# A change to a kernel

A Trainium2 kernel in raw Bass. Each change is traced through the code before it is run; then its result is given, and at the end why.

## The inputs

From the reference program:

~~~python
D_MODEL = 1024
BATCH = 1
SEQ = 256
DEPTH = 2
GRID_W = 64
CTX_LEN = 256
N_EVEN = (DEPTH + 1) // 2
N_ODD = DEPTH // 2
EPS = 1e-6
ROPE_HEAD_DIM = 64
ROPE_FREQS = ROPE_HEAD_DIM // 4
ROPE_BASE = 10000.0
SC_WIDTH = D_MODEL // 2
DA_HEADS = 4
DA_HEAD_DIM = ROPE_HEAD_DIM
DA_V_DIM = 2 * DA_HEAD_DIM
DA_QK_WIDTH = DA_HEADS * 2 * DA_HEAD_DIM
DA_WIDTH = DA_HEADS * DA_V_DIM
Q_BLOCK = 128
EVEN_SPLITS = (SC_WIDTH, 2 * SC_WIDTH, 3 * SC_WIDTH, 3 * SC_WIDTH + DA_QK_WIDTH, 3 * SC_WIDTH + 2 * DA_QK_WIDTH)
EVEN_IN = 3 * SC_WIDTH + 2 * DA_QK_WIDTH + DA_WIDTH
EVEN_OUT = SC_WIDTH + DA_WIDTH
POOL_WINDOWS = (2, 4, 8, 16)
POOL_RADII = tuple(w // 2 for w in POOL_WINDOWS)
POOL_GROUPS = 4
POOL_WIDTH = D_MODEL // 2
POOL_GROUP_DIM = POOL_WIDTH // POOL_GROUPS
RET_HEADS = 4
RET_QK_DIM = ROPE_HEAD_DIM
RET_V_DIM = 2 * RET_QK_DIM
RET_QK_WIDTH = RET_HEADS * RET_QK_DIM
RET_WIDTH = RET_HEADS * RET_V_DIM
RET_CHUNK = 128
ODD_OUT = POOL_WIDTH + RET_WIDTH
CHUNK = 64
def setup_inputs(seed=0):
    out = dict(first_inputs(seed))
    for name, value in second_inputs(seed + 1).items():
        if name != "x":
            out[name + "_2"] = value
    return out
def setup_inputs(seed=0):
    import zlib
    import numpy as np
    out = dict(_drawn_inputs(seed))
    spreads = {}
    factors = {'da_q_norm': 8.0,
     'da_k_norm': 8.0,
     'da_lq1': 8.0,
     'da_lk1': 8.0,
     'da_lq2': 8.0,
     'da_lk2': 8.0,
     'da_subln_g': 5.304,
     'pool_scale': 5.709,
     'ret_gn_g': 8.0,
     'ffn_conv_b': 8.0,
     'gdn_norm_w_2': 8.0,
     'hgrn_lb_logits_2': 8.0,
     'hgrn_norm_w_2': 8.0,
     'gla_w_gk2_2': 3.185,
     'gla_b_gk_2': 8.0,
     'gla_norm_w_2': 22.282}
    for name, (base, spread) in spreads.items():
        noise = np.random.default_rng([zlib.crc32(name.encode()), seed]).standard_normal(out[name].shape)
        drawn = base * np.exp(spread * noise) if base else spread * noise
        out[name] = __import__('jax').numpy.asarray(drawn.astype(out[name].dtype))
    for name, factor in factors.items():
        out[name] = (out[name] * factor).astype(out[name].dtype)
    return out
~~~

## The kernel

This version passes the check below. Parts that the changes do not touch are left out, as marked.

~~~python
import math
from contextlib import ExitStack, contextmanager
import numpy as np
import concourse.bass as bass
from concourse import mybir
from concourse.alu_op_type import AluOpType as ALU
F32 = mybir.dt.float32
F32R = mybir.dt.float32r
U32 = mybir.dt.uint32
ACT = mybir.ActivationFunctionType
AX_X = mybir.AxisListType.X
P = 128
D = 1024
KC = D // P
T = 256
TC = T // P
FF = 2816
FC = FF // P
# ... lines 19 to 22 left out
SLOTS = 4
AHEAD = SLOTS - 1
PARTS = (8, 8, 6)
WIDE = 16
# ... lines 27 to 29 left out
HIDDEN_ORDER = list(range(3)) + [j for beside in HIDDEN_BESIDE for j in beside]
BANKS = 4
LEVELS = 7
SUB = 16
NSUB = P // SUB
FIRST_LEVEL = 4
MOD_TILES = 16
# ... lines 37 to 54 left out
def vector_columns():
    at, n = {}, 0
# ... lines 57 to 62 left out
        at[name] = n
# ... lines 64 to 67 left out
class Signal:
    def __init__(self, sem, ahead=0):
        self.sem, self.ahead, self.tally = sem, ahead, {}
# ... lines 71 to 75 left out
    def inc(self, by=1):
        self._of("sent")[1] += by
        return self.sem, by
    def sent(self):
        return self.sem, self._value("sent") + self.ahead
    def due(self, who, n=1):
        self._of(who)[1] += n
        return self.sem, self._value(who) + self.ahead
    def free(self, who, n=1):
        self._of(who)[1] += n
        return self.sem, self._value(who)
# ... lines 87 to 89 left out
def repeat(eng, trips, *counts):
    with eng.Fori(0, trips) as i:
        for s, who, per in counts:
            t = s._of(who)
            t[0], t[1], t[2], t[3] = t[0] + t[1], 0, i, per
        yield i
    for s, who, per in counts:
        t = s._of(who)
        assert t[1] == per, (who, t, per)
        t[0], t[1], t[2] = t[0] + per * trips, 0, None
def build(nc, a, out, stop=None):
    with ExitStack() as ctx:
# ... lines 102 to 106 left out
        def signal(name, ahead=0):
            s = Signal(ctx.enter_context(nc.semaphore(name)), ahead)
            signals.append(s)
            return s
# ... lines 111 to 115 left out
        X = sb("X", [P, KC, 2 * T])
# ... lines 117 to 120 left out
        W = sb("W", [P, 8, 512])
        VC, NV = vector_columns()
        vec = sb("vec", [P, NV])
# ... lines 124 to 134 left out
        small = sb("small", [P, 160])
# ... lines 136 to 141 left out
        Fs = sb("Fs", [P, 24, 2 * T], F32R)
# ... lines 143 to 157 left out
        gb = psum("gb", [P, BANKS, 512])
        mb = psum("mb", [P, 4, 512])
# ... lines 160 to 180 left out
        lo_ready = signal("lo_ready")
        gemm_out = signal("gemm_out")
        gemm_taken = signal("gemm_taken", BANKS)
        dve_step = signal("dve_step")
# ... lines 185 to 197 left out
        centred = signal("centred")
# ... lines 199 to 201 left out
        conv_done = signal("conv_done")
        silu_done = signal("silu_done")
# ... lines 204 to 218 left out
        gn_applied = signal("gn_applied")
# ... lines 220 to 273 left out
        gate_turned = signal("gate_turned")
        gate_hi = signal("gate_hi")
        gate_lo = signal("gate_lo")
# ... lines 277 to 282 stand in the diff
        low_out = signal("low_out")
        block = ctx.enter_context(nc.Block())
        def vcol(name, i=0, n=1):
            return vec[:, VC[name] + i:VC[name] + i + n]
        plan = [("ev_in", 24, "split"), ("ev_out", 8, "split"), ("up0", 44, "split"),
                ("down0", WIDE + KC, "split"), ("od_in", 16, "split"), ("od_out", 8, "split"), ("up1", 44, "split"), ("down1", 24, "split")]
        for i, (mixer, n) in enumerate((("gdn0", 32), ("hgrn", 32), ("gla", 24), ("gdn1", 32))):
            plan += [(f"{mixer}_in", n, "split"), (f"{mixer}_out", 8, "split"), (f"up_2_{i}", 44, "split"), (f"down_2_{i}", 24, "split")]
# ... lines 291 to 301 left out
        DOWN_ASIDE = {22: SLOTS, 23: SLOTS + 1}
        aside_of.update({first_of[f"down_2_{i}"] + t: w for i in range(4) if f"down_2_{i}" in first_of for t, w in DOWN_ASIDE.items()})
        OUT_ASIDE = {4: SLOTS + 3, 5: SLOTS + 4, 6: SLOTS, 7: SLOTS + 1}
# ... lines 305 to 323 left out
        def _(sp):
            def mod_pair(g):
                sp.dma_start(mod_places[g], a["mod"].rearrange("(a m) p n -> m p a n", a=2)[g]).then_inc(*mod_first[g].inc(16))
            sp.dma_start(vec[:, :], a["vec"]).then_inc(*vec_in.inc(16))
            mod_pair(0)
            mod_pair(1)
            for g in range(2, KC):
                if g < 6:
                    rows = slice(2 * (g - 2), 2 * (g - 1))
                    sp.dma_start(X[:, rows, :], a["x"][:, rows, :]).then_inc(*x_in[g - 2].inc(16))
                mod_pair(g)
            start = 0
            for name, first, n, kind in [(name, *run, kind) for name, n, kind in plan for run in ORDER.get(name, ((0, n),))]:
                down = name.startswith("down")
                src = a[name]
                def load(chunk, part, slot, after):
# ... lines 340 to 342 left out
                    of = src[chunk] if isinstance(chunk, int) else src[bass.ds(chunk, 1)].rearrange("a p n -> p (a n)")
                    sp.dma_start(raw[:, slot, 0:blocks, :].rearrange("p k n -> p (k n)"),
                                 of[:, part * KC * P:(part * KC + blocks) * P]).then_inc(loaded[slot].sem, 16)
# ... lines 346 to 349 left out
                if name == "down0":
                    for t in range(n):
                        by, count = used(start + t - SLOTS)
                        sp.wait_ge(by.sem, count)
                        if t < WIDE:
                            to, of = raw[:, t % SLOTS], src[:, :, t * P:(t + 1) * P].rearrange("m p n -> p m n")
                        else:
                            to = raw[:, t % SLOTS, 0:FC - WIDE, :].rearrange("p k n -> p (k n)")
                            of = src[t - WIDE, :, WIDE * P:FC * P]
# ... lines 359 to 367 left out
                peel = 0 if start >= SLOTS and kinds[start - 1] == kinds[start] else per
# ... lines 369 to 386 left out
        def pool_levels(pool):
# ... lines 388 to 390 left out
            same, upper, part = (X[:, r, T + P:2 * T] for r in range(3))
# ... lines 392 to 441 left out
        class Ahead:
# ... lines 443 to 453 left out
            def skip(self, n):
                self.at += n
                self.left -= n
        ahead = {"act": Ahead(SLOTS), "dve": Ahead(AHEAD)}
# ... lines 458 to 466 left out
        def split_lo(dve, slot):
# ... lines 468 to 472 left out
            nc.vector.tensor_tensor(lo, raw[:, slot, 0:hi.shape[1]] if len(hi.shape) == 3 else like(raw[:, slot], hi), hi, ALU.subtract).then_inc(*lo_ready.inc())
        act_counts = ((hi_ready, "sent", BANKS), *((loaded[s], "act", 16) for s in range(SLOTS)), (gemm_out, "act", BANKS),
                      (gemm_taken, "act", BANKS))
        dve_counts = ((lo_ready, "sent", BANKS), (hi_ready, "dve", BANKS), (gemm_out, "dve", BANKS), (gemm_taken, "dve", BANKS))
        def act_tile(act, tiles=1, wait=False):
            for _ in range(tiles):
                here = gemm_out.due("act")
                if wait:
                    act.wait_ge(*here)
                split_hi(act, ahead["act"].next())
        def dve_tile(dve, tiles=1):
            for _ in range(tiles):
                split_lo(dve, ahead["dve"].next())
# ... lines 486 to 491 left out
        def pe_block(to, w_slot, k, x_hi, x_lo, start, stop):
            nc.tensor.matmul(to, weight_block(w_slot, 0, k), x_hi, start=start, stop=False)
            nc.tensor.matmul(to, weight_block(w_slot, 0, k), x_lo, start=False, stop=False)
            return nc.tensor.matmul(to, weight_block(w_slot, 1, k), x_hi, start=False, stop=stop)
        def rows_of(k, n):
            return Xs[:, k, 0:n], Xs[:, KC + k, 0:n]
        def pe_group(pe, first, n, ready, order=tuple(range(KC)), rows=rows_of):
            for u in range(first, first + AHEAD):
                pe.wait_ge(*lo_ready.due("pe"))
                pe.wait_ge(*gemm_taken.free("pe"))
            for k in order:
                ready(k)
                for u in range(first, first + AHEAD):
                    last = pe_block(gb[:, u % BANKS, 0:n], u % SLOTS, k, *rows(k, n), k == order[0], k == order[-1])
                    if k == order[-1]:
                        last.then_inc(*gemm_out.inc())
# ... lines 508 to 517 left out
        def pe_seq_group(pe, tiles, s, stats_at=None, last=()):
            for k in range(KC):
                pe.wait_ge(*h_ready.due("pe"))
                for u in tiles:
                    done = pe_block(gb[:, u, SEQ[s]], FIRST_ASIDE + u if u < AHEAD else u, k, Xs[:, k, SEQ[s]], Xs[:, KC + k, SEQ[s]], k == 0, k == KC - 1)
                    if k == KC - 1 and u in last:
# ... lines 524 to 530 stand in the diff
                for k in range(KC):
# ... lines 532 to 538 stand in the diff
                    pe.wait_ge(*lo_ready.due("pe"))
# ... lines 540 to 546 stand in the diff
                    for u in range(SLOTS):
                        tile(u)
        def pe_tokens(pe, tiles, n):
            with repeat(pe, tiles // SLOTS, (gemm_out, "sent", SLOTS), (gemm_taken, "pe", SLOTS), (lo_ready, "pe", SLOTS)):
                for u in range(0, SLOTS, 2):
                    pe.wait_ge(*lo_ready.due("pe", 2))
                    pe.wait_ge(*gemm_taken.free("pe", 2))
# ... lines 554 to 568 left out
        def pe_stats(pe, n, layer_norm):
# ... lines 570 to 573 left out
            if layer_norm:
                pe.wait_ge(*gemm_taken.seen("pe"))
                nc.tensor.matmul(mb[:, 2, 0:T], ones[:, :], X[:, KC - 1, 0:T], start=False, stop=True).then_inc(*mean_done.inc())
# ... lines 577 to 581 left out
        def pe_out(pe, n, ready, layer_norm=False, warm=5, order=tuple(range(KC)), rows=rows_of, aside={}):
            pe_group(pe, 0, n, ready, order, rows)
            for m in range(AHEAD, KC):
                pe.wait_ge(*lo_ready.due("pe"))
                pe.wait_ge(*gemm_taken.free("pe"))
                for k in range(KC):
                    last = pe_block(gb[:, m % BANKS, 0:n], aside.get(m, m % SLOTS), k, *rows(k, n), k == 0, k == KC - 1)
                last.then_inc(*gemm_out.inc())
            pe_stats(pe, n, layer_norm)
            pe_warm(pe, warm)
        def pe_out_by_seq(pe, ready, order):
            pe_group(pe, 0, 2 * T, ready, order, lambda k, n: mix_split(k))
            for m in range(AHEAD, KC):
                pe.wait_ge(*lo_ready.due("pe"))
                pe.wait_ge(*gemm_taken.free("pe"))
                cols = SEQ[0] if m in BY_SEQ else slice(0, 2 * T)
                for k in range(KC):
                    last = pe_block(gb[:, m % BANKS, cols], m % SLOTS, k, mix_split(k)[0][:, cols], mix_split(k)[1][:, cols], k == 0, k == KC - 1)
                last.then_inc(*(half_out if m in BY_SEQ else gemm_out).inc())
            for m in BY_SEQ:
                pe.wait_ge(*half_taken.due("pe"))
                for k in range(KC):
                    last = pe_block(gb[:, m % BANKS, SEQ[1]], m % SLOTS, k, mix_split(k)[0][:, SEQ[1]], mix_split(k)[1][:, SEQ[1]], k == 0, k == KC - 1)
# ... lines 605 to 612 stand in the diff
                    slot = aside.get(3 * m + part, (3 * m + part) % SLOTS)
                    pe.wait_ge(*lo_ready.due("pe"))
                    for b in range(blocks):
                        k = KC * part + b
                        if m == 0:
                            pe.wait_ge(*gemm_taken.seen("pe", 2 * FC + 1 - 2 * (k + 1)))
                        last = pe_block(gb[:, m % BANKS, 0:n], slot, b, hid[:, 0, k, :], hid[:, 1, k, :], k == 0, k == FC - 1)
                    last.then_inc(*gemm_out.inc())
            if stats:
                pe_stats(pe, stats, layer_norm)
                pe_warm(pe, warm)
# ... lines 624 to 628 left out
        def pe_ffn0(pe):
            pe_features(pe, 2 * FC, 2 * T, by_seq=True)
            for k in range(WIDE):
                pe.wait_ge(*lo_ready.due("pe"))
                at = HIDDEN_ORDER.index(k)
                pe.wait_ge(*hidden_ready.due("pe", at - HIDDEN_ORDER.index(k - 1) if k else 1))
# ... lines 635 to 639 left out
            pe.wait_ge(*hidden_ready.due("pe", FC - 1 - HIDDEN_ORDER.index(WIDE - 1)))
            for m in range(KC):
                pe.wait_ge(*lo_ready.due("pe"))
# ... lines 643 to 661 left out
        def dve_hidden(dve, k):
            dve.wait_ge(*hidden_hi_ready.due("dve"))
            nc.vector.tensor_tensor(Fs[:, k, :], Pj[:, k, :], hidden_hi(k), ALU.subtract).then_inc(*hidden_ready.inc())
# ... lines 665 to 685 left out
        def act_squares(act, n, tiles, beside=None):
            use_table(LN_EXP)
            for m in range(KC):
                last = m == KC - 1
                if last and tiles > 1:
                    act_tile(act)
                    for _ in range(2):
                        split_hi(act, ahead["act"].next())
                    gemm_out.due("act", 2)
                else:
                    act_tile(act, tiles - 1 if last else tiles)
# ... lines 697 to 699 left out
                nc.scalar.activation(squares_at(m, n) if m else sq_sum(n), X[:, m, 0:n], ACT.Square, scale=1 / 32).then_inc(*sq_ready.inc())
                if beside:
                    beside(m)
# ... lines 703 to 709 stand in the diff
            for m in range(KC):
                gemm_out.due("act")
                act.wait_ge(*gemm_taken.due("act"))
# ... lines 713 to 718 stand in the diff
        def act_seq_norm(act, layer, norm, beside_row, between=None):
            use_table(LN_EXP)
            for m in range(BY_SEQ[0]):
# ... lines 722 to 725 left out
                nc.scalar.activation(squares_at(m, 2 * T) if m else sq_sum(2 * T), X[:, m, :], ACT.Square, scale=1 / 32).then_inc(*sq_ready.inc())
            def square(m, s):
# ... lines 728 to 734 left out
                nc.scalar.activation(squares_at(m, 2 * T)[:, SEQ[s]], X[:, m, SEQ[s]], ACT.Square, scale=1 / 32).then_inc(*sq_ready.inc())
# ... lines 736 to 783 left out
        def dve_split(dve, src, k, n, sig):
            link(dve, nc.vector.tensor_copy(Xs[:, k, 0:n], src))
            nc.vector.tensor_tensor(Xs[:, KC + k, 0:n], src, Xs[:, k, 0:n], ALU.subtract).then_inc(*sig.inc())
        def dve_rms(dve, n):
            sum_done.due("dve_sum")
            dve.wait_ge(*rstd_ready.due("dve"))
            def norm(m):
                if m >= 4 and n > T:
                    dve.wait_ge(*h_ready.sent())
                nc.vector.tensor_tensor(normed_tile(m, n)[:, 0:n], X[:, m, 0:n], W[:, 3, 0:n], ALU.mult).then_inc(*normed.inc())
# ... lines 794 to 810 left out
        def dve_seq_norm(dve, part, layer, norm, mods_done, beside_row, beside=None, banks=None):
# ... lines 812 to 815 left out
            def sums(m, s):
# ... lines 817 to 820 left out
                if m == KC - 2:
                    dve.wait_ge(*sq_added.sent())
                    nc.vector.memset(small[:, 156:157], 0.0).then_inc(*sums_kept.inc())
# ... lines 824 to 827 left out
            def scaled(m, s):
                if m >= 4:
                    dve.wait_ge(*h_ready.sent())
                nc.vector.tensor_tensor(W[:, 4 + m % 4, SEQ[s]], X[:, m, SEQ[s]], W[:, 3, SEQ[s]], ALU.mult).then_inc(*normed.inc())
            def low(m, s):
# ... lines 833 to 836 left out
                nc.vector.tensor_tensor(Xs[:, KC + m, SEQ[s]], t, Xs[:, m, SEQ[s]], ALU.subtract).then_inc(*h_ready.inc())
            if banks:
                dve.wait_ge(*gemm_out.seen("dve"))
                for m in BY_SEQ:
                    residual(m, 0).then_inc(*dve_step.inc())
                    last = nc.vector.scalar_tensor_tensor(out=X[:, m, SEQ[1]], in0=down_banks[m][:, SEQ[1]], scalar=modv[:, 0, part * KC + m, 1:2],
                                                          in1=X[:, m, SEQ[1]], op0=ALU.mult, op1=ALU.add)
                    last.then_inc(*(wide_taken if m == KC - 1 else dve_step).inc())
                dve.wait_ge(*dve_step.sent())
                dve.wait_ge(*wide_taken.sent())
            for m in range(BY_SEQ[0]):
# ... lines 848 to 852 left out
                residual(m, 0).then_inc(*dve_step.inc())
# ... lines 854 to 878 left out
            if norm == 0:
                dve_tile(dve)
# ... lines 881 to 883 left out
            scaled(0, 1)
            scaled(1, 1)
            for k in range(KC):
# ... lines 887 to 892 stand in the diff
            return ready
        def link(dve, ins):
            ins.then_inc(*dve_step.inc())
            dve.wait_ge(*dve_step.sent())
# ... lines 897 to 899 left out
        def ln_gain(which, i, m):
            return vcol(f"{which}_g", KC * i + m), vcol(f"{which}_b", KC * i + m)
        def dve_ln(dve, which, i, split=True):
# ... lines 903 to 911 left out
            nc.vector.tensor_tensor(W[:, 3, 0:T], sbank[:, 0:T], W[:, 2, 0:T], ALU.subtract).then_inc(*moments.inc())
# ... lines 913 to 916 left out
            if split:
                gain, bias = ln_gain(which, i, 0)
                dve.wait_ge(*normed.sent())
                nc.vector.tensor_scalar(X[:, 0, 0:T], work[:, 0, :], gain, bias, ALU.mult, ALU.add).then_inc(*dve_step.inc())
            norm(1)
            for m in range(KC):
# ... lines 923 to 926 left out
                if split:
                    if m == 0:
                        dve.wait_ge(*dve_step.sent())
                    dve.wait_ge(*affine.due("dve"))
                    nc.vector.tensor_tensor(Xs[:, KC + m, 0:T], X[:, m, 0:T], Xs[:, m, 0:T], ALU.subtract).then_inc(*h_ready.inc())
                if m == 0:
                    norm(2)
        def act_ln(act, which, i, split=True):
            act.wait_ge(*mean_done.due("act"))
            nc.scalar.activation(W[:, 2, 0:T], mb[:, 2, 0:T], ACT.Square, scale=1.0 / D).then_inc(*mean_squared.inc())
            act.wait_ge(*moments.due("act"))
            alink(act, nc.scalar.activation(W[:, 3, 0:T], W[:, 3, 0:T], ACT.Ln, bias=eps[:, 1:2]))
            nc.scalar.activation(W[:, 3, T:2 * T], W[:, 3, 0:T], ACT.Exp, scale=-0.5).then_inc(*rstd_ready.inc())
            for m in range(KC):
                act.wait_ge(*normed.due("act"))
                gain, bias = ln_gain(which, i, m)
                if split:
                    last = nc.scalar.activation(Xs[:, m, 0:T], work[:, m, :], ACT.Identity, bias=bias, scale=gain)
# ... lines 945 to 950 stand in the diff
                return
            dve.wait_ge(*gemm_taken.seen("dve"))
            if layer_norm:
                if m > 1:
                    dve.wait_ge(*x_added.sent())
                nc.vector.tensor_tensor(x_sum, X[:, 0, 0:T] if m == 1 else x_sum, X[:, m, 0:T], ALU.add).then_inc(*x_added.inc())
# ... lines 957 to 959 left out
            nc.vector.tensor_tensor(sq_sum(n), sq_sum(n), squares_at(m, n), ALU.add).then_inc(*sq_added.inc())
            if m == KC - 2:
                dve.wait_ge(*sq_added.sent())
# ... lines 963 to 969 stand in the diff
                gemm_taken.due("dve")
                if layer is None:
                    nc.vector.scalar_tensor_tensor(out=X[:, m, 0:T], in0=X[:, m, 0:T], scalar=DN_ALPHA, in1=gb[:, m % BANKS, 0:T],
                                                   op0=ALU.mult, op1=ALU.add).then_inc(*gemm_taken.inc())
                else:
# ... lines 975 to 982 stand in the diff
                dve_tile(dve, (tiles if held else tiles - 1) if tiles > 1 else 0 if held else 1)
                if beside:
                    beside(m)
                dve.wait_ge(*gemm_out.due("dve", tiles))
                gemm_taken.due("dve")
                if layer is None:
                    last = nc.vector.scalar_tensor_tensor(out=X[:, m, 0:T], in0=X[:, m, 0:T], scalar=DN_ALPHA,
                                                          in1=gb[:, m % BANKS, 0:T], op0=ALU.mult, op1=ALU.add)
                else:
                    bank = banks[m] if banks else gb[:, m % BANKS, :]
                    for s in range(n // T):
# ... lines 994 to 997 left out
                        if s + 1 < n // T:
                            last.then_inc(*dve_step.inc())
# ... lines 1000 to 1004 left out
        def dve_down1(dve):
            for m in range(KC):
# ... lines 1007 to 1012 left out
                if last:
                    dve.wait_ge(*gemm_taken.seen("dve"))
                    dve_split(dve, X[:, m, 0:T], m, T, h_ready)
                else:
                    dve_tile(dve)
                    dve.wait_ge(*row_hi.due("dve"))
                    nc.vector.tensor_tensor(Xs[:, KC + m, 0:T], X[:, m, 0:T], Xs[:, m, 0:T], ALU.subtract).then_inc(*h_ready.inc())
        def act_down1(act):
            for m in range(KC):
                act_tile(act, 3)
                last = gemm_taken.due("act")
# ... lines 1024 to 1037 stand in the diff
                        tap = [at(VC["ffn_conv"] + 66 * layer + 22 * t) for t in range(3)]
                        t = W[:, 6 + u, 0:n]
                        t3, a3 = (z.rearrange("p (s t) -> p s t", t=T) for z in (t, ab))
                        link(dve, nc.vector.tensor_scalar(t, ab, tap[1], at(VC["ffn_conv_b"] + 22 * layer), ALU.mult, ALU.add))
                        link(dve, nc.vector.scalar_tensor_tensor(out=t3[:, :, 1:T], in0=a3[:, :, 0:T - 1], scalar=tap[0],
                                                                 in1=t3[:, :, 1:T], op0=ALU.mult, op1=ALU.add))
                        nc.vector.scalar_tensor_tensor(out=t3[:, :, 0:T - 1], in0=a3[:, :, 1:T], scalar=tap[2],
                                                       in1=t3[:, :, 0:T - 1], op0=ALU.mult, op1=ALU.add).then_inc(*conv_done.inc())
                    dve_tile(dve)
                    dve.wait_ge(*gemm_out.due("dve"))
                    dve.wait_ge(*silu_done.due("dve"))
                    gemm_taken.due("dve", 2)
                    g = W[:, 4 + u, 0:n]
                    jj = slice(j, j + 1) if isinstance(i, int) else bass.ds(j, 1)
                    if split:
                        link(dve, nc.vector.tensor_tensor(g, g, bb, ALU.mult))
                        link(dve, nc.vector.tensor_copy(hid[:, 0, jj, :], g))
                        nc.vector.tensor_tensor(hid[:, 1, jj, :], g, hid[:, 0, jj, :], ALU.subtract).then_inc(*gemm_taken.inc(2))
                    else:
                        nc.vector.tensor_tensor(Pj[:, jj, 0:n], g, bb, ALU.mult).then_inc(*gemm_taken.inc(2))
                    if mods is not None and not isinstance(i, int):
                        for v in (2 * u, 2 * u + 1):
# ... lines 1060 to 1090 stand in the diff
                pair()
        def act_keep(act, chunks, to, src, func=ACT.Identity):
            if func == ACT.Silu:
                use_table(SILU)
            with repeat(act, chunks // BANKS, *act_counts, (gemm_taken, "sent", BANKS)) as i:
                for u in range(BANKS):
                    act_tile(act, 1, wait=True)
                    gemm_taken.due("act")
                    nc.scalar.activation(to(i * BANKS + u), src(gb[:, u, :]), func).then_inc(*gemm_taken.inc())
# ... lines 1100 to 1102 left out
            with repeat(act, tiles // BANKS, *act_counts, (gemm_taken, "sent", BANKS)) as i:
# ... lines 1104 to 1115 left out
        def gn_sums(pe, which, parts=1, banks=score_banks, start=True):
# ... lines 1117 to 1126 left out
        def gn_roots(act, items, out=0, parts=1, banks=score_banks, floor=eps[:, 0:1], square=None):
# ... lines 1128 to 1132 left out
            def hi(i):
                src, _, gate = items[i]
# ... lines 1135 to 1152 left out
        def gn_dve_out(dve, items, parts=1, out=0):
            n = 2 * T // parts
            def gated(i):
                dve.wait_ge(*gn_sq.due("dve"))
                src, gains, gate = items[i]
                if gate is None:
                    nc.vector.tensor_scalar(src, src, gains[0], None, ALU.mult).then_inc(*dve_step.inc())
                    return
                for q in range(len(gains)):
                    at = slice(q, q + 1) if len(gains) > 1 else slice(0, 2)
                    nc.vector.scalar_tensor_tensor(out=gate[:, at], in0=src[:, at], scalar=gains[q], in1=gate[:, at],
                                                   op0=ALU.mult, op1=ALU.mult).then_inc(*dve_step.inc())
            def apply(i):
                src, gains, gate = items[i]
# ... lines 1167 to 1175 left out
            def lo(i):
                src, _, gate = items[i]
# ... lines 1178 to 1204 left out
        MOD_TURNS = (range(0, 4), range(4, 6), range(6, 7), range(7, 8))
# ... lines 1206 to 1241 left out
        def pe_first_rows(pe):
            def ready(k):
# ... lines 1244 to 1295 left out
        def dve_first(dve):
# ... lines 1297 to 1304 left out
            def split(m):
# ... lines 1306 to 1336 left out
        def dve_mod(dve, b):
            dve.wait_ge(*mod_turned.due("dve"))
            at = slice(MOD_TURNS[b].start, MOD_TURNS[b].stop)
            n = len(MOD_TURNS[b])
            to = modv[:, 0, 0:MOD_TILES, :].rearrange("p (a m) s -> p m a s", a=2)[:, at]
            bias = vcol("mod_b", 0, MOD_TILES).rearrange("p (a m) -> p m a", a=2)[:, at].unsqueeze(3).broadcast_to([P, n, 2, 2])
            link(dve, nc.vector.tensor_tensor(to, turned_mods(b).rearrange("p (m a s) -> p m a s", m=n, a=2), bias, ALU.add))
            gain = vcol("norm1_g", at.start, n).unsqueeze(2).broadcast_to([P, n, 2])
# ... lines 1345 to 1347 left out
        def dve_mod_tile(dve, at, u):
            dve.wait_ge(*mod_loaded[u].due("dve", 16))
            here = slice(at, at + 1) if isinstance(at, int) else bass.ds(at, 1)
# ... lines 1351 to 1385 left out
        def pe_even(pe):
# ... lines 1387 to 1431 left out
            def mix(u):
# ... lines 1433 to 1465 left out
        def act_even(act):
# ... lines 1467 to 1508 left out
            def exps(u):
# ... lines 1510 to 1513 left out
                for m in range(2):
                    c = 16 + 2 * (u % 2) + m
                    last = nc.scalar.activation(expd[:, m, 0:n], score_pair(u)[:, m, 0:n], ACT.Exp,
                                                bias=small[:, c:c + 1], scale=0.125, accum_out=small[:, c + 4:c + 5])
# ... lines 1518 to 1553 left out
        def dve_even(dve):
# ... lines 1555 to 1597 left out
            def conv(c, step):
# ... lines 1599 to 1676 left out
        def pe_odd(pe):
# ... lines 1678 to 1683 left out
            def pair(u, n, between):
                pe.wait_ge(*lo_ready.due("pe", 2))
                pe.wait_ge(*gemm_taken.free("pe", 2))
                per = n // P // 2
                for t in range(n // P):
                    to = gb[:, u + t // per, (t % per) * T:(t % per + 1) * T].rearrange("p (a c) -> p a c", a=2)
                    cols = slice(t * P, (t + 1) * P)
                    for k in range(KC):
                        h, l = w_hi[:, u:u + 2, k, :], w_lo[:, u:u + 2, k, :]
                        nc.tensor.matmul(to, Xs[:, k, cols], h, start=k == 0, stop=False)
                        nc.tensor.matmul(to, Xs[:, KC + k, cols], h, start=False, stop=False)
                        last = nc.tensor.matmul(to, Xs[:, k, cols], l, start=False, stop=k == KC - 1)
                    if t == n // P - 1:
                        last.then_inc(*gemm_out.inc(2))
                    if t in between:
                        between[t]()
# ... lines 1700 to 1763 left out
            def ready(k):
# ... lines 1765 to 1771 left out
        def act_odd_keep(act, t, to, func=ACT.Identity):
# ... lines 1773 to 1930 left out
        late = [sbank[:, :], mb[:, 1, :], mb[:, 2, :], mb[:, 0, :]]
        aside = [sbank[:, :], mb[:, 2, :]]
# ... lines 1933 to 1946 left out
        def pe_gdn(pe, i, ready):
# ... lines 1948 to 1997 left out
            def gather():
# ... lines 1999 to 2001 left out
                for r in range(1, SUB):
                    at = T + r * SUB - (8 if r >= 8 else 0)
# ... lines 2004 to 2161 left out
            for g in range(4):
# ... lines 2163 to 2168 left out
                    nc.tensor.matmul(to[:, P:T], state[:, h, :], q_dec[:, h, :], start=True, stop=False)
                    last = nc.tensor.matmul(to[:, P:T], v_new[1][:, h, :], att_T[:, h, 1, :], start=False, stop=True)
                last.then_inc(*pe_a.inc())
# ... lines 2172 to 2178 stand in the diff
            first = 2 if mixer in ("gdn0", "gdn1") else 0
            bank = lambda g: gb[:, (first + g) % 4, :].rearrange("p (h t) -> p h t", h=2)
            return [(bank(g), [gain], P2[:, 24 + 2 * g:26 + 2 * g, :]) for g in range(HG // 2)]
        def act_gdn(act, i):
            use_table(SILU)
            def silu(n):
                c, m = conv_of(n)
                act.wait_ge(*conv_done.due("act"))
                nc.scalar.activation(P2[:, c, :], W[:, 4 + m % 3, 0:T], ACT.Silu).then_inc(*conv_kept.inc())
# ... lines 2188 to 2192 left out
            def smalls():
# ... lines 2194 to 2198 left out
                nc.scalar.activation(ln_t, ln_t, ACT.Ln, bias=ones[:, 0:1]).then_inc(*smalls_exp.inc())
# ... lines 2200 to 2228 left out
            def keep_cols(g):
                act.wait_ge(*rows_out.due("act", 17 if g == 0 else 1))
                nc.scalar.activation(X[:, :, T:2 * T].rearrange("p h (m c) -> p h m c", c=SUB)[:, :, :, 4 * g:4 * g + 4],
                                     late[g].rearrange("p (c h m) -> p h m c", c=4, h=HG), ACT.Identity).then_inc(*rows_act.inc())
            def keep_keys(p):
# ... lines 2234 to 2236 left out
                for hh in range(2):
                    h = 2 * p + hh
                    both = pair_of(aside[p % 2])[:, hh, :]
# ... lines 2240 to 2242 left out
            for n, (kind, h) in enumerate(GDN_TILES):
# ... lines 2244 to 2249 left out
                else:
                    c, m = conv_of(n)
                    act.wait_ge(*conv_kept.free("act"))
# ... lines 2253 to 2320 left out
        def dve_gdn(dve, i):
            def conv(n):
# ... lines 2323 to 2372 left out
            def lows(p):
                dve.wait_ge(*rows_out.due("dve"))
                pair = lambda z: z[:, 2 * p:2 * p + 2].rearrange("p h a t -> p (h a) t")
# ... lines 2376 to 2475 left out
            for l in range(FIRST_LEVEL, LEVELS):
                for g in range(4):
# ... lines 2478 to 2480 left out
                    pair = lambda z: z[:, 2 * g:2 * g + 2].rearrange("p h a t -> p (h a) t")
# ... lines 2482 to 2497 left out
        class Gla:
            def __init__(self, name, heads):
# ... lines 2500 to 2502 left out
                at = 2 * n
# ... lines 2504 to 2514 left out
            def log_gate(self, half, h, t):
                at = t * self.heads * P + h * P
# ... lines 2517 to 2536 left out
        def pe_gla_core(pe, z):
            def exponents(u):
                g, pair = z.units[u]
# ... lines 2540 to 2598 left out
            w = D // z.heads
            for c in range(KC):
                h, off = c * P // w, c * P
                to = gb[:, c // 2, (c % 2) * T:(c % 2 + 1) * T]
                first = z.rows[:, 2 * h:2 * z.heads + h + 1:2 * z.heads - h, :]
                nc.tensor.matmul(to.rearrange("p (a i) -> p a i", a=2), z.v[:, 0, off:off + P], first, start=True, stop=False)
                last = nc.tensor.matmul(to[:, P:T], z.v[:, 1, off:off + P], z.rows[:, 2 * h + 1, :], start=False, stop=True)
                if c % 2:
                    last.then_inc(*head_out.inc())
# ... lines 2608 to 2614 stand in the diff
                for l in levels_of(pair):
                    if l not in HIGH:
                        continue
# ... lines 2618 to 2647 left out
        def dve_gla_core(dve, z):
            def rows(u):
                g, pair = z.units[u]
# ... lines 2651 to 2672 left out
            def place(u):
                g, pair = z.units[u]
# ... lines 2675 to 2805 left out
        def act_gla(act):
# ... lines 2807 to 2815 left out
            nc.scalar.activation(gate_log32, gate_log32, ACT.Ln, bias=ones[:, 0:1]).then_inc(*gate_log.inc())
# ... lines 2817 to 2821 left out
        def dve_gla(dve):
# ... lines 2823 to 2830 left out
            nc.vector.scalar_tensor_tensor(out=gate_log32, in0=gate_y, scalar=0.0, in1=gate_log32, op0=ALU.min, op1=ALU.subtract).then_inc(*gate_turned.inc())
            dve.wait_ge(*gate_turned.sent())
            dve.wait_ge(*gate_hi.due("dve"))
            nc.vector.tensor_tensor(Xs[:, KC:KC + 4, T:2 * T], M[:, 0:4, :], Xs[:, 0:4, T:2 * T], ALU.subtract).then_inc(*gate_lo.inc())
# ... lines 2835 to 2841 left out
        def _(pe):
# ... lines 2843 to 2850 left out
            if "up1" in names:
                pe_ffn(pe, T, 0)
            for i, mixer in second:
# ... lines 2854 to 2860 stand in the diff
            if "ev_in" in names:
                act_even(act)
                act_seq_norm(act, 0, 1, EV_BESIDE)
            if "up0" in names:
                act_ffn(act, 0, 2 * T, split=False)
                act_down0(act)
                act_seq_norm(act, 1, 0, DOWN0_BESIDE, between=lambda m: act_odd_early(act, m))
            if "od_in" in names:
                act_odd(act)
                act_out(act)
                act_rms(act, 1, 1, T)
            if "up1" in names:
                act_ffn(act, 1, T)
                act_down1(act)
# ... lines 2875 to 2884 stand in the diff
        def _(dve):
            dve.wait_ge(*vec_in.due("dve", 16))
            dve.wait_ge(*consts_rest.due("dve", 16 * len(FIRST_CONSTS)))
            nc.vector.tensor_tensor(small[0:64, 0:2], vec[0:64, VC["lam"]:VC["lam"] + 4:2], vec[0:64, VC["lam"] + 1:VC["lam"] + 4:2],
# ... lines 2889 to 2900 left out
            if "od_in" in names:
                dve_odd(dve)
                dve_out(dve, 1)
                dve_rms(dve, T)
            if "up1" in names:
                dve_ffn(dve, 1, T)
                dve_down1(dve)
# ... lines 2908 to 2919 stand in the diff
    i = np.arange(P)
    halves = ((i[:, None] // 64) == (i[None, :] // 64)).astype(np.float32)
    swap = np.zeros((P, P), np.float32)
# ... lines 2923 to 2956 left out
def lay_out(v):
# ... lines 2958 to 2994 left out
    vec = {
# ... lines 2996 to 3006 left out
    at, n = vector_columns()
# ... lines 3008 to 3022 left out
~~~

## The check

Each version is built for the chip and then run in the instruction-level simulator with its race detector on. The run must end, and the outputs must be finite and agree with the reference within bounds. A version can fail by a data race, a semaphore race, a deadlock, NaN or inf, wrong values, a read of memory that it has not written, or a refusal by the build. The simulator fills memory that was never written with NaN and refuses most reads of bytes that still belong to an earlier tile.

## Change 1, to the kernel above

~~~diff
--- before.py
+++ after.py
@@ -277,6 +277,10 @@
         spans = signal("spans")
         spans_exp = signal("spans_exp")
         level_rows = signal("level_rows")
+        gain_hi = signal("gain_hi")
+        gain_rows = signal("gain_rows")
+        late_normed = signal("late_normed")
+        mean_kept = signal("mean_kept")
         low_ones = signal("low_ones")
         low_rank = signal("low_rank")
         low_kept = signal("low_kept")
@@ -524,7 +528,7 @@
                         done.then_inc(*gemm_out.inc())
                 if k == stats_at:
                     pe_seq_stats(pe, 1)
-        def pe_features(pe, tiles, n, ready=None, by_seq=False):
+        def pe_features(pe, tiles, n, ready=None, by_seq=False, gain=False):
             def tile(u):
                 pe.wait_ge(*lo_ready.due("pe"))
                 pe.wait_ge(*gemm_taken.free("pe"))
@@ -532,7 +536,10 @@
                     last = pe_block(gb[:, u % BANKS, 0:n], u % SLOTS, k, Xs[:, k, 0:n], Xs[:, KC + k, 0:n], k == 0, k == KC - 1)
                 last.then_inc(*gemm_out.inc())
             peel = SLOTS if ready or by_seq or tiles == SLOTS else 0
-            if ready:
+            if gain:
+                pe_gained(pe)
+                pe_group(pe, 1, n, ready)
+            elif ready:
                 pe_group(pe, 0, n, ready)
             if by_seq:
                 for u in range(AHEAD):
@@ -540,7 +547,7 @@
                     pe.wait_ge(*gemm_taken.free("pe"))
                 pe_seq_group(pe, range(AHEAD), 0, stats_at=1)
                 pe_seq_group(pe, range(AHEAD), 1, last=range(AHEAD))
-            for u in range(AHEAD if ready or by_seq else 0, peel):
+            for u in range(SLOTS if gain else AHEAD if ready or by_seq else 0, peel):
                 tile(u)
             if tiles > peel:
                 with repeat(pe, (tiles - peel) // SLOTS, (gemm_out, "sent", SLOTS), (gemm_taken, "pe", SLOTS), (lo_ready, "pe", SLOTS)):
@@ -605,8 +612,8 @@
                     if m == BY_SEQ[0] and k == 3:
                         pe_seq_stats(pe, 0)
                 last.then_inc(*gemm_out.inc())
-        def pe_ffn(pe, n, stats, layer_norm=False, warm=5, aside={}):
-            pe_features(pe, 2 * FC, n, pe_h(pe))
+        def pe_ffn(pe, n, stats, layer_norm=False, warm=5, aside={}, gain=False):
+            pe_features(pe, 2 * FC, n, pe_h(pe), gain=gain)
             for m in range(KC):
                 pe.wait_ge(*gemm_taken.free("pe"))
                 for part, blocks in enumerate(PARTS):
@@ -703,7 +710,7 @@
                 if last and tiles == 1:
                     act_tile(act, 1)
             sq_added.due("act")
-        def act_out(act):
+        def act_out(act, mixer=None):
             use_table(LN_EXP)
             for _ in range(3):
                 split_hi(act, ahead["act"].next())
@@ -713,6 +720,8 @@
                 if m > 2:
                     act.wait_ge(*sq_added.due("act"))
                 nc.scalar.activation(squares_at(m, T) if m else sq_sum(T), X[:, m, 0:T], ACT.Square, scale=1 / 32).then_inc(*sq_ready.inc())
+                if mixer is not None:
+                    act_gained(act, "mix", mixer, m)
                 for _ in range(1 if 2 <= m < KC - 1 else 0):
                     split_hi(act, ahead["act"].next())
             sq_added.due("act")
@@ -887,6 +896,40 @@
                 if k + 2 < KC:
                     scaled(k + 2, 1)
                 low(k, 1)
+        GN = T + 2
+        gained = lambda part, m, n=GN: Fs[:, KC * part + m, 0:n]
+        def gain_columns(which, i, part):
+            at = VC[f"{which}_g"]
+            both = vec[:, at:at + VC[f"{which}_b"] - at + 32].rearrange("p (a c) -> p c a", a=2)
+            return Fs[:, KC * part:KC * part + KC, T:GN], both[:, KC * i:KC * i + KC, :]
+        def act_gained(act, which, i, m):
+            if m == 0:
+                to, of = gain_columns(which, i, 0)
+                nc.scalar.activation(to, of, ACT.Identity)
+            nc.scalar.activation(gained(0, m, T), X[:, m, 0:T], ACT.Identity, scale=ln_gain(which, i, m)[0]).then_inc(*gain_hi.inc())
+        def dve_gained(dve, which, i, m):
+            dve.wait_ge(*gain_hi.due("dve"))
+            if m == 0:
+                to, of = gain_columns(which, i, 1)
+                nc.vector.tensor_tensor(to, of, gain_columns(which, i, 0)[0], ALU.subtract)
+            nc.vector.scalar_tensor_tensor(out=gained(1, m, T), in0=X[:, m, 0:T], scalar=ln_gain(which, i, m)[0], in1=gained(0, m, T),
+                                           op0=ALU.mult, op1=ALU.subtract).then_inc(*gain_rows.inc())
+        def pe_gained(pe):
+            pe.wait_ge(*lo_ready.due("pe"))
+            pe.wait_ge(*gemm_taken.free("pe"))
+            for k in range(KC):
+                pe.wait_ge(*gain_rows.due("pe"))
+                last = pe_block(gb[:, 0, 0:GN], 0, k, gained(0, k), gained(1, k), k == 0, k == KC - 1)
+            last.then_inc(*gemm_out.inc())
+        def dve_late_norm(dve):
+            acc, mean, to = gb[:, 0, :], W[:, 2, T:2 * T], W[:, 6, 0:T]
+            dve.wait_ge(*gemm_out.due("dve"))
+            nc.vector.tensor_scalar(small[:, 158:159], acc[:, T:T + 1], -1.0, None, ALU.mult).then_inc(*dve_step.inc())
+            nc.vector.tensor_copy(small[:, 159:160], acc[:, T + 1:T + 2])
+            dve.wait_ge(*dve_step.sent())
+            dve.wait_ge(*mean_kept.due("dve"))
+            link(dve, nc.vector.scalar_tensor_tensor(out=to, in0=mean, scalar=small[:, 158:159], in1=acc[:, 0:T], op0=ALU.mult, op1=ALU.add))
+            nc.vector.tensor_tensor(to, to, W[:, 3, T:2 * T], ALU.mult).then_inc(*late_normed.inc())
         def pe_h(pe):
             def ready(k):
                 pe.wait_ge(*h_ready.due("pe"))
@@ -945,6 +988,8 @@
                 if m or not split:
                     last = nc.scalar.activation(X[:, m, 0:T], work[:, m, :], ACT.Identity, bias=bias, scale=gain)
                 last.then_inc(*(affine if split else final_made).inc())
+            if which == "mix":
+                nc.scalar.activation(W[:, 2, T:2 * T], mb[:, 2, 0:T], ACT.Identity, scale=1.0 / D).then_inc(*mean_kept.inc())
         def dve_sums(dve, m, n, layer_norm):
             sq_ready.due("dve")
             if m == 0 or m == KC - 1:
@@ -963,7 +1008,7 @@
                 if layer_norm:
                     dve.wait_ge(*x_added.sent())
                 nc.vector.memset(small[:, 156:157], 0.0).then_inc(*sums_kept.inc())
-        def dve_out(dve, layer=None):
+        def dve_out(dve, layer=None, mixer=None):
             dve_tile(dve, 4)
             for m in range(KC):
                 dve.wait_ge(*gemm_out.due("dve"))
@@ -975,8 +1020,13 @@
                     nc.vector.scalar_tensor_tensor(out=X[:, m, 0:T], in0=gb[:, m % BANKS, 0:T], scalar=modv[:, layer, 2 * KC + m, 0:1],
                                                    in1=X[:, m, 0:T], op0=ALU.mult, op1=ALU.add).then_inc(*gemm_taken.inc())
                 dve_sums(dve, m, T, layer is None)
+                if mixer is not None and m:
+                    dve_gained(dve, "mix", mixer, m - 1)
                 if 3 <= m < KC - 1:
                     dve_tile(dve)
+            if mixer is not None:
+                dve_gained(dve, "mix", mixer, KC - 1)
+                dve_tile(dve)
         def dve_residual(dve, layer, part, n, tiles, beside=None, stats=0, banks=None):
             for m in range(KC):
                 held = stats and m == KC - 1
@@ -1024,14 +1074,18 @@
                 if m < KC - 1:
                     act.wait_ge(*last)
                     nc.scalar.activation(Xs[:, m, 0:T], X[:, m, 0:T], ACT.Identity).then_inc(*row_hi.inc())
-        def dve_ffn(dve, layer, n, split=True, mods=None):
+        def dve_ffn(dve, layer, n, split=True, mods=None, gain=False):
             conv = layer is not None
             def pair(i):
                 for u in range(2):
-                    j = i * 2 + u
+                    late = gain and isinstance(i, int) and u == 0
+                    j = i * 2 + (u if isinstance(i, int) else u + 2 * gain)
                     ab, bb = gb[:, 2 * u, 0:n], gb[:, 2 * u + 1, 0:n]
-                    dve_tile(dve)
-                    here = gemm_out.due("dve")
+                    if late:
+                        dve_late_norm(dve)
+                    else:
+                        dve_tile(dve)
+                        here = gemm_out.due("dve")
                     if conv:
                         dve.wait_ge(*here)
                         at = lambda c: vec[:, bass.ds(i * 2 + (u + c), 1)] if not isinstance(i, int) else vec[:, j + c:j + c + 1]
@@ -1060,31 +1114,39 @@
                             dve_mod_tile(dve, i * 4 + (MOD_TILES + mods + v), v)
             steps = 2 * ((2 if conv else 0) + (2 if split else 0) + (4 if mods is not None else 0))
             last = 0 if split else 1
-            with repeat(dve, FC // 2 - last, *dve_counts, (gemm_taken, "sent", 4), (silu_done, "dve", 2),
+            if gain:
+                pair(0)
+            with repeat(dve, FC // 2 - last - gain, *dve_counts, (gemm_taken, "sent", 4), (silu_done, "dve", 2),
                         *(((dve_step, "sent", steps),) if steps else ()), *(((conv_done, "sent", 2),) if conv else ()),
                         *(((mod_used, "sent", 4), *((mod_loaded[u], "dve", 16) for u in range(4))) if mods is not None else ())) as i:
                 pair(i)
-            ahead["dve"].skip(4 * (FC // 2 - last - 1))
+            ahead["dve"].skip(4 * (FC // 2 - last - 1 - gain))
             if last:
                 for k in range(EARLY):
                     dve_hidden(dve, k)
                 pair(FC // 2 - 1)
-        def act_ffn(act, layer, n, split=True):
+        def act_ffn(act, layer, n, split=True, gain=False):
             conv = layer is not None
             use_table(SILU)
-            def pair():
+            def pair(first=False):
                 for u in range(2):
                     act_tile(act, 1, wait=not conv)
                     if conv:
                         act.wait_ge(*conv_done.due("act"))
                     src = W[:, 6 + u, 0:n] if conv else gb[:, 2 * u, 0:n]
-                    nc.scalar.activation(W[:, 4 + u, 0:n], src, ACT.Silu).then_inc(*silu_done.inc())
+                    if first and u == 0:
+                        act.wait_ge(*late_normed.due("act"))
+                        nc.scalar.activation(W[:, 4, 0:n], W[:, 6, 0:n], ACT.Silu, bias=small[:, 159:160]).then_inc(*silu_done.inc())
+                    else:
+                        nc.scalar.activation(W[:, 4 + u, 0:n], src, ACT.Silu).then_inc(*silu_done.inc())
                     act_tile(act, 1)
                     gemm_taken.due("act", 2)
             last = 0 if split else 1
-            with repeat(act, FC // 2 - last, *act_counts, (silu_done, "sent", 2), *(((conv_done, "act", 2),) if conv else ())):
+            if gain:
+                pair(first=True)
+            with repeat(act, FC // 2 - last - gain, *act_counts, (silu_done, "sent", 2), *(((conv_done, "act", 2),) if conv else ())):
                 pair()
-            ahead["act"].skip(4 * (FC // 2 - last - 1))
+            ahead["act"].skip(4 * (FC // 2 - last - 1 - gain))
             if last:
                 for k in range(EARLY):
                     act_hidden(act, k, BANKS)
@@ -2172,7 +2234,7 @@
                 if g:
                     gn_sums(pe, (g - 1,), start=False)
             gn_sums(pe, (3,), start=False)
-            pe_out(pe, T, lambda k: None if k % 2 else pe.wait_ge(*gn_applied.due("pe")), layer_norm=True, aside=OUT_ASIDE)
+            pe_out(pe, T, lambda k: None if k % 2 else pe.wait_ge(*gn_applied.due("pe")), layer_norm=True, warm=0, aside=OUT_ASIDE)
         inv_base = {"pe": 0}
         def head_items(mixer):
             gain = {"gdn0": vcol("gdn_norm", 0), "gdn1": vcol("gdn_norm", 1), "hgrn": vcol("hgrn_norm")}[mixer]
@@ -2608,7 +2670,7 @@
                     if c > 1:
                         gn_sums(pe, (c // 2 - 1,), z.parts)
             gn_sums(pe, (3,), z.parts)
-            pe_out(pe, T, lambda k: None if k % 2 else pe.wait_ge(*gn_applied.due("pe")), layer_norm=True, aside=OUT_ASIDE)
+            pe_out(pe, T, lambda k: None if k % 2 else pe.wait_ge(*gn_applied.due("pe")), layer_norm=True, warm=0, aside=OUT_ASIDE)
         def act_gla_core(act, z):
             def place_high(u):
                 g, pair = z.units[u]
@@ -2854,7 +2916,7 @@
                 if f"{mixer}_in" in names:
                     {"hgrn": pe_hgrn, "gla": pe_gla}.get(mixer, lambda e, r: pe_gdn(e, i // 3, r))(pe, pe_h(pe))
                 if f"up_2_{i}" in names:
-                    pe_ffn(pe, T, T, layer_norm=True, warm=4 if i < 3 else 0, aside=DOWN_ASIDE)
+                    pe_ffn(pe, T, T, layer_norm=True, warm=4 if i < 3 else 0, aside=DOWN_ASIDE, gain=True)
         @block.scalar
         def _(act):
             act_first(act)
@@ -2875,10 +2937,10 @@
             for i, mixer in second:
                 if f"{mixer}_in" in names:
                     {"hgrn": act_hgrn, "gla": act_gla}.get(mixer, lambda e: act_gdn(e, i // 3))(act)
-                    act_out(act)
+                    act_out(act, mixer=i)
                     act_ln(act, "mix", i)
                 if f"up_2_{i}" in names:
-                    act_ffn(act, None, T)
+                    act_ffn(act, None, T, gain=True)
                     act_squares(act, T, 3, beside=(lambda m: act_bounds(act, m)) if i == 0 else None)
                     act_ln(act, "ffn", i, i < 3)
         @block.vector
@@ -2908,12 +2970,12 @@
             for i, mixer in second:
                 if f"{mixer}_in" in names:
                     {"hgrn": dve_hgrn, "gla": dve_gla}.get(mixer, lambda e: dve_gdn(e, i // 3))(dve)
-                    dve_out(dve)
+                    dve_out(dve, mixer=i)
                     dve_ln(dve, "mix", i)
                     if i == 0:
                         nc.vector.memset(small[:, 157:158], 0.0).then_inc(*inv_free.inc())
                 if f"up_2_{i}" in names:
-                    dve_ffn(dve, None, T)
+                    dve_ffn(dve, None, T, gain=True)
                     dve_residual(dve, None, 0, T, 3, stats=T, beside=(lambda m: dve_bounds(dve, m)) if i == 0 else None)
                     dve_ln(dve, "ffn", i, i < 3)
 def shape_tables():
~~~

### Trace

1. Hunks in order:
- Four signals: `gain_hi`, `gain_rows`, `late_normed`, `mean_kept`.
- `pe_features` and `pe_ffn` take `gain`: tile 0 goes through `pe_gained`, tiles 1..3 through `pe_group(pe, 1, n, ready)`, and the peel is empty.
- `act_out` calls `act_gained` after each square.
- New helpers write `Fs` rows 0..15, columns 0..257; `small[:, 158:160]`; `W[:, 6, 0:T]`; they use bank `gb[:, 0]`.
- `act_ln` for "mix" writes `W[:, 2, T:2T]` from `mb[:, 2, 0:T]`.
- `dve_out` calls `dve_gained` and one more `dve_tile`.
- `dve_ffn` and `act_ffn` peel pair 0 and shorten the loops.
- `warm=0` after the mixers, and the call sites.

2. Algebra. The up projection's input is (x − mean)·rstd·g + b. `gained` holds g·x in columns 0..255. `gain_columns` puts g in column 256 and b in column 257, so `acc[:, T]` is Wᵀg and `acc[:, T + 1]` is Wᵀb. `dve_late_norm` forms (acc − mean·Wᵀg)·rstd, and ScalarE adds Wᵀb as `bias=small[:, 159:160]` inside Silu. The Trainium skill gives ACTIVATE as func(scale·in + bias), which matches. The mean is `mb[:, 2]` scaled by 1/D, and rstd is `W[:, 3, T:2T]`, the Exp output. The algebra is exact. The slice in `gain_columns` puts the bias column right only if the `_b` columns start 32 after `_g`. `vector_columns` is left out; `ln_gain` with `KC * i + m` for i up to 3 fits a width of 32.

3. Legality. `gb[:, 0, 0:258]` is 1032 bytes, inside a 2 KiB bank. The moving operand has 258 columns, below 512. `to` is [P, 8, 2], and so is `both[:, KC*i:KC*i+KC, :]`. Each VectorE instruction in `dve_late_norm` has at most one PSUM tensor input. The scalar [P, 1] operands are fp32 in SBUF. `small` has 160 columns, so 159 is the last legal index.

4. Tile accounting on ScalarE. It is 4 ahead, so out tiles 0..3 are split on entry. `act_out` splits three (4..6), then one at each of m = 2..6: out 7, up 0..3. `pair(first=True)` splits up 4..7, and ten loop trips split the next 40. Before it was eleven trips of 4, also 44. The skip is 4·(11−0−1−1) = 36, the nine later trips. The number and order of `act_tile` calls against `gemm_out.due("act")` are unchanged, so slot reuse is guarded as before.

5. Tile accounting on VectorE. It is 3 ahead: `dve_tile(dve, 4)` covers out 3..6, and m = 3..6 cover out 7 and up 0, 1, 2. The new `dve_tile` after the loop covers up 3. In `pair(0)` the late branch skips one tile, then up 4, 5 and 6 follow. The total is unchanged. Is hi of up 3 there in time? ScalarE splits it at m = 6 of `act_out`, which needs no later VectorE work. Is the slot 3 low part free? Out tile 7 sits aside by `OUT_ASIDE`, so slot 3 was last used by out 3, whose `gemm_out` VectorE waited on at m = 3.

6. Deadlock on PE? `pe_gained` takes one `lo_ready` and one `gemm_taken`, then eight `gain_rows`. `pe_group(pe, 1, ...)` takes `lo_ready` for up 1, 2, 3. All four lows exist before `dve_ln` starts, so PE can drain `h_ready` while VectorE is still in `dve_ln`. Without the moved tile, up 3 would have waited behind the late norm; the new line covers it. `gemm_out` increments keep the order 0, 1, 2, 3.

7. Cycle in the out phase? At m, VectorE increments `gemm_taken`, runs `dve_sums`, then waits for gain_hi of m−1. ScalarE gives that after square m−1, needing `gemm_taken` m−1 and, for m > 3, an earlier `sq_added`. Trip m = 1 waits for row 0; m = 5 waits for row 4; the final call waits for row 7, after ScalarE's square 7. Nothing there depends on a later VectorE step. In `pair(0)` ScalarE waits `gemm_out` of tile 0, then `late_normed`; VectorE gives that before asking for hi of up 4. No cycle appears.

8. Unsignalled writes. The columns `gain_columns(which, i, 0)` carry no increment, but the next activation does; the Trainium skill states strict FIFO for the ScalarE and VectorE queues, and `act_ln` already lets one later increment stand for `Xs` and `X`. The low columns precede the increment of `gain_rows`; the copy to `small[:, 159]` precedes `late_normed`. Reads on the same engine need more: `small[:, 158]` is covered by `dve.wait_ge(*dve_step.sent())`, and `to` by `link`.

9. Overwrites of X. Does the normalisation in place destroy a row still to be scaled? `act_ln` follows all `act_gained` on ScalarE and waits `normed`, which VectorE issues after all `dve_gained`. VectorE's own write of `X[:, 0, 0:T]` comes after its waits on `gain_hi`. Both are closed.

10. `W[:, 6, 0:T]` and `W[:, 2, T:2T]`. If `work` overlays W rows 4..7, ScalarE still reads it in `act_ln`; `mean_kept` is incremented after that loop, and VectorE waits on it before writing `to`. `mb[:, 2]` is read after the loop; PE's next printed writer is the FFN statistics, far later, and `warm=0` removes the warm matmuls between. rstd was written before `mean_kept` on ScalarE.

11. `Fs` lifetime. Hidden rows may overlay `Fs`; `hid` is first written after VectorE waits `gemm_out` of tile 0, incremented by the last matmul of `pe_gained`, and the skill states that matmuls complete in program order. Whether the mixer or an aside weight slot keeps live data in rows 0..15 stands in lines left out.

12. Bank 0: PE rewrites it in the loop only after `gemm_taken.inc(2)`, which follows VectorE's late read; ScalarE does not read bank 0 for that tile. Banks 1..3 are separate. Loop j becomes `i*2 + u + 2`, running 2..21, with 0 and 1 peeled.

13. Weighing: no printed line yields a certain fault. The riskiest new access is the write to `Fs` during the out projection; on the printed side it is closed by `gain_rows` and tile 0's `gemm_out`, with its other users unseen. The forecast is a pass, with the remaining risk a race over `Fs` or `W`.

Verdict before the run: it passes the check (chance of passing: 77 in 100).

### Result

The version passed the check. It also gave the right result on a Trainium2 chip.

## Why change 1 passed

A near version failed with a data race:

~~~text
PsumBankConflict: PSUM bank conflict (core 0): DVE READ(mb) and the earlier Activation READ(mb) both use PSUM bank 6, partitions 0-31, and nothing orders them: the earlier instruction is Activation instruction #811 and engine DVE is only synchronized with Activation instructions through #810.
Prior Instruction I-16573 : ACT Activation out=[dt.float32@W_set+1280:[[4096, 128], [1, 256]]] in=[dt.float32@mb_set+1024:[[2048, 128], [1, 256]], 0, 0.0009765625, 0] func=ActivationFunctionType.Identity 
[cut]
~~~

From that version to this one:

~~~diff
--- before.py
+++ after.py
@@ -281,4 +281,5 @@
         gain_rows = signal("gain_rows")
         late_normed = signal("late_normed")
+        mean_kept = signal("mean_kept")
         low_ones = signal("low_ones")
         low_rank = signal("low_rank")
@@ -927,4 +928,5 @@
             nc.vector.tensor_copy(small[:, 159:160], acc[:, T + 1:T + 2])
             dve.wait_ge(*dve_step.sent())
+            dve.wait_ge(*mean_kept.due("dve"))
             link(dve, nc.vector.scalar_tensor_tensor(out=to, in0=mean, scalar=small[:, 158:159], in1=acc[:, 0:T], op0=ALU.mult, op1=ALU.add))
             nc.vector.tensor_tensor(to, to, W[:, 3, T:2 * T], ALU.mult).then_inc(*late_normed.inc())
@@ -976,6 +978,4 @@
             act.wait_ge(*mean_done.due("act"))
             nc.scalar.activation(W[:, 2, 0:T], mb[:, 2, 0:T], ACT.Square, scale=1.0 / D).then_inc(*mean_squared.inc())
-            if which == "mix":
-                nc.scalar.activation(W[:, 2, T:2 * T], mb[:, 2, 0:T], ACT.Identity, scale=1.0 / D)
             act.wait_ge(*moments.due("act"))
             alink(act, nc.scalar.activation(W[:, 3, 0:T], W[:, 3, 0:T], ACT.Ln, bias=eps[:, 1:2]))
@@ -989,4 +989,6 @@
                     last = nc.scalar.activation(X[:, m, 0:T], work[:, m, :], ACT.Identity, bias=bias, scale=gain)
                 last.then_inc(*(affine if split else final_made).inc())
+            if which == "mix":
+                nc.scalar.activation(W[:, 2, T:2 * T], mb[:, 2, 0:T], ACT.Identity, scale=1.0 / D).then_inc(*mean_kept.inc())
         def dve_sums(dve, m, n, layer_norm):
             sq_ready.due("dve")
~~~

The easiest place to break was the mean copy in `act_ln`, which reads `mb[:, 2, 0:T]`. In the near version it stood straight after the Square that increments `mean_squared`, with no increment of its own. The message names it: Activation #811 reads `mb_set+1024`, which is `mb[:, 2]`, with scale 0.0009765625 = 1/D, and writes `W_set+1280`, which is `W[:, 2, T:2 * T]`. VectorE was synchronized only through #810, likely the Square, so its own read of bank 6 could overlap. The message does not print that read; it is likely the mean subtraction behind `normed` in `dve_ln`, whose line is left out.

The rule comes from the PSUM skill page and the message: two engines on one bank and quadrant conflict, reads against reads included.

This version puts the copy after the loop. There `act.wait_ge(*normed.due("act"))` has been met for all eight rows, so VectorE's normalising reads are over. The subtraction printed in the row loop of `dve_ln` reads only X and Xs, and the only PSUM that `dve_late_norm` reads is `gb`. Since the copy now comes late, `dve.wait_ge(*mean_kept.due("dve"))` orders VectorE's read of `W[:, 2, T:2 * T]` after it.

The trace in hindsight. The forecast was right. No step's statement is false. Step 10 came nearest to deciding: it saw that the copy follows the loop and that `mean_kept` guards the W buffers. It tested `mb[:, 2]` only against PE writers and never against VectorE reads of that bank, which is the fault the near version had. Step 9 quoted the `normed` wait that closes it, but for X alone. Step 13 ranked `Fs` as riskiest instead.

Steps 2, 10 and 11 rested on left-out lines: the `_b` column offset, the place of `work`, what the warm matmuls touch, and the other users of `Fs` rows 0 to 15. The pass settles those doubts for this version in the simulator, and the chip run gave the right result.

To carry over. When a change adds a ScalarE read of a PSUM bank, check it against VectorE reads of the same bank as well as PE writes, and find the wait that orders each pair. When such a copy is moved later, check that its consumer waits for the copy itself.
